# A change to a kernel

A Trainium2 kernel in Tile for eight cores. Each change is traced through the code before it is run; then its result is given, and at the end why.

## The inputs

From the reference program:

~~~python
D_MODEL = 1024
BATCH = 1
SEQ = 256
DEPTH = 2
GRID_W = 64
CTX_LEN = 256
EPS = 1e-6
N_MOD = 9
MIX_W = D_MODEL
POOL_W = MIX_W // 4
GLA_W = MIX_W // 4
ATT_W = MIX_W // 4
FNET_W = MIX_W - POOL_W - GLA_W - ATT_W
POOL_WINDOWS = (2, 4, 8, 16)
POOL_GW = POOL_W // len(POOL_WINDOWS)
GLA_HEADS = 4
GLA_DV = GLA_W // GLA_HEADS
GLA_DK = GLA_DV // 2
GLA_RANK = 16
GLA_TAU = 16.0
GLA_CHUNK = 64
ATT_HD = 64
ATT_QH = ATT_W // ATT_HD
ATT_KVH = 2
ATT_GROUP = ATT_QH // ATT_KVH
ROPE_FREQS = ATT_HD // 4
ROPE_THETA = 10000.0
Q_BLOCK = 128
FNET_HEADS = 4
FNET_HD = FNET_W // FNET_HEADS
D_FF = 2816
PROJ_SIZES = (POOL_W,
              GLA_HEADS * GLA_DK, GLA_HEADS * GLA_DK, GLA_W, GLA_RANK, GLA_RANK, GLA_W,
              ATT_QH * ATT_HD, ATT_KVH * ATT_HD, ATT_KVH * ATT_HD,
              FNET_W)
D_IN = sum(PROJ_SIZES)
kernel_name = 'hybrid_parallel_group_diffusion_block'
_drawn_inputs = setup_float32
def setup_float32(seed: int = 0) -> dict:
    key = jax.random.key(0)
    ks = jax.random.split(key, 24)
    f32 = jnp.float32
    L, D = DEPTH, D_MODEL
    def nrm(k, shape, s):
        return jax.random.normal(k, shape, f32) * s
    return {
        'x': nrm(ks[0], (BATCH, SEQ, D), 1.0),
        'c': nrm(ks[1], (BATCH, D), 1.0),
        'ctx': nrm(ks[2], (BATCH, CTX_LEN, D), 1.0),
        'c_ctx': nrm(ks[3], (D,), 1.0),
        'w_mod': nrm(ks[4], (L, D, N_MOD * D), 0.5 * D ** -0.5),
        'b_mod': nrm(ks[5], (L, N_MOD * D), 0.01),
        'norm_g': 1.0 + nrm(ks[6], (L, 3, D), 0.02),
        'ffn_wg': nrm(ks[7], (L, 2, D, D_FF), D ** -0.5),
        'ffn_wu': nrm(ks[8], (L, 2, D, D_FF), D ** -0.5),
        'ffn_wd': nrm(ks[9], (L, 2, D_FF, D), D_FF ** -0.5),
        'w_in': nrm(ks[10], (L, D, D_IN), D ** -0.5),
        'w_out': nrm(ks[11], (L, MIX_W, D), MIX_W ** -0.5),
        'pool_w': nrm(ks[12], (L, len(POOL_WINDOWS), POOL_GW, POOL_GW), POOL_GW ** -0.5),
        'pool_scale': 1.0 + nrm(ks[13], (L, POOL_W), 0.1),
        'gla_wa': nrm(ks[14], (L, 2, GLA_RANK, GLA_HEADS * GLA_DK), GLA_RANK ** -0.5),
        'gla_ba': nrm(ks[15], (L, 2, GLA_HEADS * GLA_DK), 0.1),
        'gla_norm': 1.0 + nrm(ks[16], (L, GLA_DV), 0.02),
        'att_qnorm': 1.0 + nrm(ks[17], (L, ATT_HD), 0.02),
        'att_knorm': 1.0 + nrm(ks[18], (L, ATT_HD), 0.02),
        'fnet_w': nrm(ks[19], (L, FNET_W, FNET_W), FNET_W ** -0.5),
        'final_norm': 1.0 + nrm(ks[20], (D,), 0.02),
    }
def setup_float32(seed=0):
    import zlib
    import numpy as np
    out = dict(_drawn_inputs(seed))
    spreads = {}
    factors = {'b_mod': 4.073,
     'norm_g': 5.725,
     'pool_scale': 2.929,
     'gla_ba': 8.0,
     'gla_norm': 8.0,
     'att_qnorm': 8.0,
     'att_knorm': 8.0,
     'final_norm': 2.955}
    for name, (base, spread) in spreads.items():
        noise = np.random.default_rng([zlib.crc32(name.encode()), seed]).standard_normal(out[name].shape)
        drawn = base * np.exp(spread * noise) if base else spread * noise
        out[name] = __import__('jax').numpy.asarray(drawn.astype(out[name].dtype))
    for name, factor in factors.items():
        out[name] = (out[name] * factor).astype(out[name].dtype)
    return out
def setup_inputs():
    return {k: jnp.asarray(v).astype(jnp.bfloat16) for k, v in setup_float32(0).items()}
~~~

## The kernel

This version passes the check below. Parts that the changes do not touch are left out, as marked.

~~~python
import heapq
import ml_dtypes
import numpy as np
from concourse import bass, mybir
from concourse.kernels.custom_comms.mesh import tile_mesh_einops_device
BF = mybir.dt.bfloat16
HF = mybir.dt.float16
HS = 64.0
F32 = mybir.dt.float32
I32 = mybir.dt.int32
ACT = mybir.ActivationFunctionType
ALU = mybir.AluOpType
AX = mybir.AxisListType
GROUPS = [list(range(8))]
EPS = 1e-6
EPS_HI = float(np.float32(EPS).astype(ml_dtypes.bfloat16))
EPS_LO = EPS - EPS_HI
ALLC = ("core_a", "core_b", "hbm")
FT = [(0, 128), (128, 128), (256, 96)]
STREAMS = ("C", "L")
def input_shard_spec():
    return {
# ... lines 23 to 103 left out
def kernel(tc, ins, outs, dbg=None):
# ... lines 105 to 107 left out
    with tc.sbuf_pool(name="cst", bufs=1) as cp, \
# ... lines 109 to 111 left out
        def const(shape, dt, name):
            return cp.tile(shape, dt, name=name)
        def bank(dt=F32, cols=512, parts=128):
            return pp.tile([parts, cols], dt, name="bank", tag="bank", bufs=8)
        def wtile(shape, name, bufs=2, dt=BF):
            return wp.tile(shape, dt, name=name, tag=name, bufs=bufs)
        def act(shape, dt, name, bufs=1):
            return ap.tile(shape, dt, name=name, tag=name, bufs=bufs)
        def dump(name, ap_):
            if dbg is not None:
                dbg(nc, name, ap_)
# ... lines 123 to 137 left out
        def wm_tile(k):
            l, lo, n, _ = wmods[k]
            wmods[k][3] = cp.tile([128, 8, n * 128], BF, name=f"wmod{k}", tag=f"wmod{k % 2}", bufs=1)
            return wmods[k][3]
        def wm_src(k):
            l, lo, n, _ = wmods[k]
            return ins["w_mod"][l, :, bass.ds(pid * (n * 128) + lo, n * 128)].rearrange("(c p) n -> p c n", p=128)
# ... lines 145 to 152 left out
        def mm(*args, **kw):
            last_pe[0] = nc.tensor.matmul(*args, **kw)
            return last_pe[0]
        def keep_warm(b, n, cols=256):
            for _ in range(n):
                nc.tensor.matmul(b[:, 0:cols], identh[:], big_warm[:, 0:cols], start=True, stop=True)
        def ld(out, in_):
            i = nc.sync.dma_start(out=out, in_=in_)
            if held[0] is not None:
                tc.add_manual_dep(i.ins, held[0].ins.name,
                                  mybir.DependencyInfo(mybir.DependencyClass.Sync, mybir.DependencyReason.DATA), reason="pace")
        def load_wmod(k):
            t, src = wm_tile(k), wm_src(k)
            n = 2 if wmods[k][2] == 3 else 4
            for h in range(n):
                w = 8 // n
                ld(out=t[:, w * h:w * h + w, :], in_=src[:, w * h:w * h + w, :])
                yield
# ... lines 171 to 206 left out
        def load_small():
            for dd in range(2):
                nc.scalar.dma_start(out=wa[16 * dd:16 * dd + 16, :, 32 * dd:32 * dd + 32], in_=ins["gla_wa"][:, dd].rearrange("l r k -> r l k"))
            nc.scalar.dma_start(out=ba[:], in_=ins["gla_ba"][:].rearrange("l d k -> l (d k)").unsqueeze(0))
            nc.scalar.dma_start(out=smallb[0:32, :], in_=ins["gla_norm"][:].rearrange("l v -> v l"))
            nc.scalar.dma_start(out=smallb[64:96, :], in_=ins["pool_scale"][:].rearrange("l v -> v l"))
            nc.scalar.dma_start(out=bd[0:64, :, 0:32], in_=ins["pool_w"][:, 0].rearrange("l c d -> c l d"))
            for k, name in enumerate(("att_qnorm", "att_knorm")):
                nc.scalar.dma_start(out=gq[:, :, k, :], in_=ins[name][:].partition_broadcast(128))
# ... lines 216 to 222 left out
            def cols(dst, lo, n):
                ld(out=dst, in_=w_in[:, bass.ds(lo, n) if not isinstance(lo, int) else slice(lo, lo + n)]
                                  .rearrange("(c p) n -> p c n", p=128))
# ... lines 226 to 316 left out
        def first_transposes():
            px = bank(BF, 1024)
            for c in range(8):
                nc.tensor.transpose(px[:, 64 * c:64 * c + 64], xrows[:, 128 * c:128 * c + 128], identb[0:64, 0:64])
            for s, name in enumerate(STREAMS):
                x[name] = const([128, 8, 32], F32, "x" + name)
                nc.vector.tensor_copy(x[name][:], px[:, 0:512].rearrange("p (c t) -> p c t", c=8)[:, :, 32 * s:32 * s + 32])
            pst = bank(BF, 1024)
            nc.tensor.transpose(pst[:, 0:16], stage[0:16, :], identb[0:16, 0:16])
            nc.scalar.activation(sc[:, 1, :], pst[:, 0:8], ACT.Silu)
            nc.scalar.activation(sc[:, 0, :], pst[:, 8:16], ACT.Silu)
        def gain_transposes():
            pn = bank(BF, 1024)
            nc.tensor.transpose(pn[:, 0:72], stage[:, :], identb[0:72, 0:72])
            nc.tensor.transpose(pn[:, 72:144], bst[:, 0, :], identb[0:72, 0:72])
            nc.tensor.transpose(pn[:, 144:216], bst[:, 1, :], identb[0:72, 0:72])
            nc.vector.tensor_copy(gains[:], pn[:, 0:216])
        def bmod(l):
            return gains[:, 72 + 72 * l:144 + 72 * l]
        mod = [const([128, 72, 2], F32, f"mod{l}") for l in range(2)]
        mine_copy, last_dve = [None], [None]
        def compute_mod(k):
            l, lo, n, w = wmods[k]
            pm = bank()
            for b in range(n):
                for c in range(8):
                    mm(pm[:, 2 * b:2 * b + 2], w[:, c, 128 * b:128 * b + 128], sc[:, :, c],
                                     start=c == 0, stop=c == 7)
            mine = const([128, 2 * n], F32, f"modmine{k}")
            mine_copy[0] = nc.vector.tensor_copy(mine[:], pm[:, 0:2 * n])
            allm = const([128, 8, 2 * n], F32, f"modall{k}")
            tile_mesh_einops_device(tc, allm[:], mine[:], repeat="R p f -> S p R f", replica_groups=GROUPS, stream="M")
            wmods[k][3] = allm
        def finish_mod(k):
            l, lo, n, allm = wmods[k]
            b0 = lo // 128
            nc.vector.tensor_tensor(mod[l][:, b0:b0 + 8 * n, :], allm[:].rearrange("p r (b s) -> p (r b) s", s=2),
                                    bmod(l)[:, b0:b0 + 8 * n].unsqueeze(2).broadcast_to([128, 8 * n, 2]), op=ALU.add)
        A = [const([128, 3, 8, 2], F32, f"A{l}") for l in range(2)]
        G = [const([128, 3, 8, 2], F32, f"G{l}") for l in range(2)]
        def parts(l):
            return mod[l][:].rearrange("p (j k c) s -> p j k c s", j=3, k=3)
        def scales(l, js):
            gn = gains[:, 16 + 24 * l:40 + 24 * l].rearrange("p (j c) -> p j c", j=3)[:, js]
            for k in range(js.stop - js.start):
                j = js.start + k
                last_dve[0] = nc.vector.scalar_tensor_tensor(A[l][:, j], parts(l)[:, j, 1], 1.0,
                                               gn[:, k].unsqueeze(2).broadcast_to([128, 8, 2]), op0=ALU.add, op1=ALU.mult)
        def gates(l, js):
            for j in range(js.start, js.stop):
                nc.vector.tensor_scalar(G[l][:, j], parts(l)[:, j, 2], 1.0 if j == 1 else 0.5 * HS, None, op0=ALU.mult)
        def mods(l, j, s):
            si = STREAMS.index(s)
            return A[l][:, j, :, si], parts(l)[:, j, 0, :, si]
        def gate_of(l, j, s):
            return G[l][:, j, :, STREAMS.index(s)]
        def bc_t(v8):
            return v8.unsqueeze(2).broadcast_to([128, 8, 32])
        def bc_c(v32):
            return v32.unsqueeze(1).broadcast_to([128, 8, 32])
        def rsqrt(v, tag, T, by_act):
            n = v.shape[1]
            y = act([128, n], F32, "ny" + tag)
            if by_act:
                nc.scalar.activation(y[:], v, ACT.Ln)
                yield T + 0.3
                nc.scalar.activation(y[:], y[:], ACT.Exp, scale=-0.5)
                yield T + 0.6
            else:
                h = act([128, n], I32, "nh" + tag)
                nc.vector.tensor_scalar(h[:], v.bitcast(I32), 1, None, op0=ALU.logical_shift_right)
                yield T + 0.2
                nc.vector.tensor_scalar(y[:].bitcast(I32), h[:], -1.0, 1597463007.0, op0=ALU.mult, op1=ALU.add)
                u, q = act([128, n], F32, "nu" + tag), act([128, n], F32, "nq" + tag)
                yield T + 0.4
                nc.vector.tensor_tensor(u[:], y[:], v, op=ALU.mult)
                yield T + 0.65
                nc.vector.tensor_tensor(u[:], u[:], y[:], op=ALU.mult)
                yield T + 0.9
                nc.vector.tensor_scalar(q[:], u[:], 0.375, -1.25, op0=ALU.mult, op1=ALU.add)
                yield T + 1.15
                nc.vector.tensor_tensor(u[:], u[:], q[:], op=ALU.mult)
                yield T + 1.4
                nc.vector.scalar_tensor_tensor(y[:], u[:], 1.875, y[:], op0=ALU.add, op1=ALU.mult)
                yield T + 1.6
            return y
        def norm_stats(s, T, by_act):
            sq = act([128, 8, 32], BF, "sq" + s)
            nc.scalar.activation(sq[:], x[s][:], ACT.Square)
            yield T + 0.4
            ps = bank()
            mm(ps[:, 0:32], ones2[:], epsr[:, 0:32], start=True, stop=False)
            for c in range(8):
                mm(ps[:, 0:32], onesd[:], sq[:, c, :], start=False, stop=c == 7)
            yield T + 0.8
            return (yield from rsqrt(ps[:, 0:32], s, T + 0.8, by_act))
        full, got, hids = {}, {}, {}
        SCF = 3
        def pieces(s, l, j, kind):
            return 2
        def gather(s, h, p=0, n=1):
            if p == 0:
                full[s] = []
            f = act([128, 8 // n, 8, 32], HF, f"full{n}{p}" + s)
            full[s].append(f)
            tile_mesh_einops_device(tc, f[:], h, repeat="R p c t -> S p c R t", replica_groups=GROUPS, stream=s + "AB"[p])
        begun = []
        def norm_begin(cs):
            if not begun:
                begun.extend([act([128, 8, 32], BF, "sqL"), act([128, 8, 32], F32, "xaL"), bank()])
                mm(begun[2][:, 0:32], ones2[:], epsr[:, 0:32], start=True, stop=False)
            sq, xa, ps = begun
            nc.scalar.activation(sq[:, cs], x["L"][:, cs], ACT.Square)
            nc.vector.tensor_tensor(xa[:, cs], x["L"][:, cs], mods(1, 2, "L")[0][:, cs].unsqueeze(2).broadcast_to([128, 4, 32]), op=ALU.mult)
            for c in range(cs.start, cs.stop):
                mm(ps[:, 0:32], onesd[:], sq[:, c, :], start=False, stop=c == 7)
        def norm_gather(s, l, j, T, by_act):
            a, sh = mods(l, j, s)
            if (s, l, j) == ("L", 1, 2):
                xa = begun[1]
                r = yield from rsqrt(begun[2][:, 0:32], s, T + 0.8, by_act)
            else:
                xa = act([128, 8, 32], F32, "xa" + s)
                nc.vector.tensor_tensor(xa[:], x[s][:], bc_t(a), op=ALU.mult)
                r = yield from norm_stats(s, T, by_act)
            n = pieces(s, l, j, "ag")
            w = 8 // n
            for p in range(n):
                cs = slice(w * p, w * p + w)
                nc.vector.tensor_tensor(xa[:, cs], xa[:, cs], r[:].unsqueeze(1).broadcast_to([128, w, 32]), op=ALU.mult)
                if n == 1:
                    yield T + (1.8 if by_act else 2.85)
                h = act([128, w, 32], HF, f"h{n}{p}" + s)
                nc.vector.tensor_tensor(h[:], xa[:, cs], sh[:, cs].unsqueeze(2).broadcast_to([128, w, 32]), op=ALU.add)
                gather(s, h[:], p, n)
        def scatter(s, gate, mats, T, nfill=0, npc=1, alone=False):
            w = 8 // npc
            part = [act([128, w, 8, 32], HF, f"part{npc}{p}" + s) for p in range(npc)]
            got[s] = []
            n, early = len(mats), 3
            pds = {}
            def products(oc, ks):
                if oc not in pds:
                    pds[oc] = bank()
                for k in ks:
                    lhs, rhs = mats[k]
                    mm(pds[oc][:, 0:256], lhs(oc), rhs, start=k == 0, stop=k == n - 1)
            if nfill:
                pds[0] = bank()
                keep_warm(pds[0], nfill)
            for oc in range(early):
                products(oc, range(n - 1))
            if nfill:
                pds[early] = bank()
                keep_warm(pds[early], nfill)
            yield T + 0.131 * (n - 1) * early
            for oc in range(8):
                products(oc, range(n - 1, n) if oc < early else range(n))
                yield T + 0.131 * ((n - 1) * max(early, oc + 1) + oc + 1)
                src = pds[oc][:, 0:256].rearrange("p (s t) -> p s t", s=8)
                dst = part[oc // w][:, oc % w, :, :]
                if oc % (2 if alone else 3):
                    nc.scalar.activation(dst, src, ACT.Copy, scale=gate[:, oc:oc + 1])
                else:
                    nc.vector.tensor_scalar(dst, src, gate[:, oc:oc + 1], None, op0=ALU.mult)
                if oc % w == w - 1:
                    g = act([128, 8, w, 32], HF, f"got{npc}{oc // w}" + s)
                    got[s].append(g)
                    tile_mesh_einops_device(tc, g[:], part[oc // w][:],
                                            rearrange="R p c S t -> S p R c t", replica_groups=GROUPS, stream=s + "AB"[oc // w])
        def reduce_dve(s, T):
            n = len(got[s])
            w = 8 // n
            for p, g in enumerate(got[s]):
                t4, t2 = act([128, 4, w, 32], HF, f"t4{p}" + s), act([128, 2, w, 32], HF, f"t2{p}" + s)
                t1 = act([128, w, 32], F32, f"t1{p}" + s)
                nc.vector.tensor_tensor(t4[:], g[:, 0:4], g[:, 4:8], op=ALU.add)
                nc.vector.tensor_tensor(t2[:], t4[:, 0:2], t4[:, 2:4], op=ALU.add)
                nc.vector.tensor_tensor(t1[:], t2[:, 0], t2[:, 1], op=ALU.add)
                cs = slice(w * p, w * p + w)
                nc.vector.tensor_tensor(x[s][:, cs], x[s][:, cs], t1[:], op=ALU.add)
                yield T + 1.1 * (p + 1)
        def reduce_add(s, T, nfill=0, after=None, late=1.1):
            n = len(got[s])
            xs, c = x[s][:].rearrange("p c t -> p (c t)"), 256 // n
            for p, g in enumerate(got[s]):
                ps = bank()
                keep_warm(ps, nfill if p else 0)
                for r in range(8):
                    mm(ps[:, 0:c], identh[:], g[:, r, :, :].rearrange("p c t -> p (c t)"), start=r == 0, stop=r == 7)
                if p and after is not None:
                    after(slice(0, 4))
                if p == n - 1:
                    yield T + late
                cs = slice(c * p, c * p + c)
                nc.vector.tensor_tensor(xs[:, cs], xs[:, cs], ps[:, 0:c], op=ALU.add)
            if after is not None:
                after(slice(4, 8))
            yield T + 1.5
        fin = []
        def final_begin(cs):
            xa, xs = act([128, 4, 32], F32, f"xf{cs.start}"), x["L"][:, cs]
            sq = act([128, 4, 32], BF, f"sqf{cs.start}")
            nc.scalar.activation(sq[:], xs, ACT.Square)
            nc.vector.tensor_tensor(xa[:], xs, final_g[:, cs].unsqueeze(2).broadcast_to([128, 4, 32]), op=ALU.mult)
            if not fin:
                fin.extend([[bank(parts=32) for _ in range(4)], bank(parts=32)])
                mm(fin[1][:, 0:1], epsr[:, 0:32], ones2[:, 0:1], start=True, stop=False)
            for c in range(4):
                mm(fin[1][:, 0:1], sq[:, c, :], onesd[:, 0:1], start=False, stop=cs.start + c == 7)
            for c in range(4):
                nc.tensor.transpose(fin[0][(cs.start + c) // 2][:, 128 * (c % 2):128 * (c % 2) + 128], xa[:, c, :], ident32)
        def ffn(s, l, j, T):
            wg, wu, wd = ffnw[l, j]
            hid, h = act([128, 3, 256], HF, "hid" + s), full[s]
            for f, (lo, m) in enumerate(FT):
                pg = bank()
                if f == 0 and (l, j) == (1, 1):
                    keep_warm(pg, 12)
                pu = pg[0:m, 256:512]
                if f == 0 and (l, j) == (1, 1):
                    pu = bank()[0:m, 0:256]
                    for cs in (range(4), range(4, 8)):
                        for o, w in ((pg[0:m, 0:256], wg), (pu, wu)):
                            for c in cs:
                                mm(o, w[:, c, lo:lo + m], flat(h, c), start=c == 0, stop=c == 7)
                for g, w in ((0, wg), (1, wu)) if (f, l, j) != (0, 1, 1) else ():
                    for c in range(8):
                        mm(pg[0:m, 256 * g:256 * g + 256], w[:, c, lo:lo + m], flat(h, c), start=c == 0, stop=c == 7)
                    yield T + 2.3 * f + 1.15 * g + (0.75 if f == 2 and g == 1 else 1.15)
                sg = act([128, 256], F32, "sg" + s)
                nc.scalar.activation(sg[0:m, :], pg[0:m, 0:256], ACT.Silu)
                nc.vector.scalar_tensor_tensor(hid[0:m, f, :], sg[0:m, :], 1.0 / HS, pu, op0=ALU.mult, op1=ALU.mult)
            yield T + 7.1
            gate = gate_of(l, 0 if j == 0 else 2, s)
            yield from scatter(s, gate, [(lambda oc, f=f, m=m: wd[0:m, f, 128 * oc:128 * oc + 128], hid[0:m, f, :])
                                         for f, (lo, m) in enumerate(FT)], T + 7.1, 0, pieces(s, l, j, "ffn"), (l, j) == (1, 1))
            R = T + (11.9 if (s, j) == ("L", 0) else 13.4)
            yield R
            if (s, l, j) in [('C', 1, 0), ('L', 1, 0), ('C', 0, 1), ('L', 0, 1)]:
                yield from reduce_dve(s, R + 0.0)
            else:
                yield from reduce_add(s, R, 3 if (l, j) == (1, 1) else 0, final_begin if (l, j) == (1, 1) else None)
            dump(f"x{l}{'ac'[j]}{s}", x[s])
        def flat(h, c):
            k = 8 // len(h)
            return h[c // k][:, c % k, :, :].rearrange("p r t -> p (r t)")
        FILL0 = {"C": 0, "L": 1}
        kt_keep, vv_keep = {}, {}
        big = {}
        for k, shp, dt in (("cn", [128, 2, 256], BF), ("sn", [128, 2, 256], BF), ("pool", [128, 2, 256], BF), ("mask", [128, 768], BF),
                           ("dec", [128, 12 * 128 + 4], HF), ("sel", [128, 256], HF), ("half", [128, 2], F32)):
            big[k] = const(shp, dt, "big_" + k)
        def load_big():
            ld(out=big["dec"][:], in_=consts["dec"][:])
            yield
            ld(out=big["mask"][:], in_=consts["mask"][:])
            ld(out=big["sel"][:], in_=consts["sel"][bass.ds(half * 128, 128), :])
            ld(out=big["half"][:], in_=consts["half"][bass.ds(half * 128, 128), :])
            yield
            ld(out=big["cn"][:], in_=consts["cn"][:].rearrange("(t p) n -> p t n", p=128))
            ld(out=big["sn"][:], in_=consts["sn"][:].rearrange("(t p) n -> p t n", p=128))
            ld(out=big["pool"][:], in_=consts["pool"][:].rearrange("h a b -> (h a) b")[bass.ds(head * 256, 256), :]
                              .rearrange("(t p) n -> p t n", p=128))
            yield
        rTs = {s: const([128, 256], HF, "rT" + s) for s in STREAMS}
        dup = const([128, 128], HF, "dup")
        nc.gpsimd.memset(dup[64:128, :], 0.0)
        for q in range(4):
            rows = slice(64 + 32 * (q // 2), 96 + 32 * (q // 2))
            nc.gpsimd.tensor_copy(dup[rows, 32 * q:32 * q + 32], identh[rows, rows])
        onesh = const([1, 128], HF, "onesh")
        nc.vector.memset(onesh[:], 1.0)
        ys = {s: const([128, 256], HF, "y" + s) for s in STREAMS}
        y2s = {s: const([128, 2, 128], HF, "y2" + s) for s in STREAMS}
        for s in STREAMS:
            nc.vector.memset(ys[s][32:64, :], 0.0)
            nc.vector.memset(y2s[s][64:128], 0.0)
        kz = {s: const([128, 2, 2, 64], HF, "kz" + s) for s in STREAMS}
        for s in STREAMS:
            nc.vector.memset(kz[s][:], 0.0)
        kz = {s: const([128, 2, 2, 64], HF, "kz" + s) for s in STREAMS}
        for s in STREAMS:
            nc.vector.memset(kz[s][:], 0.0)
        state = const([64, 9, 64], F32, "state")
        nc.vector.memset(state[:, 0, :], 0.0)
        def mix(s, l, with_out, T):
            m = mixw[l]
            wc, wt, h = m["wc"], m["wt"], full[s]
            lat = s == "L"
            def fill(b, n):
                keep_warm(b, n if l == 1 else n * FILL0[s] // 2)
            def cm(dst, lo, n):
                for c in range(8):
                    mm(dst, wc[:, c, lo:lo + n], flat(h, c), start=c == 0, stop=c == 7)
            def tm(t, cs=range(8)):
                for c in cs:
                    mm(p4v[:, t, :], flat(h, c)[:, 128 * t:128 * t + 128], wt[:, c, :], start=c == 0, stop=c == 7)
            p3 = bank()
            fill(p3, (8 if l == 0 else 0) if lat else 4)
            cm(p3[:, 0:256], 0, 128)
            yield T + 0.9
            rT = rTs[s]
            nc.scalar.copy(rT[:], p3[:, 0:256])
            p4 = bank()
            p4v = p4[:].rearrange("p (t n) -> p t n", t=2)
            front = lat and l == 1
            tm(0, range(4 if front else 8))
            yield T + (1.2 if front else 1.5)
            pz = bank()
            for t in range(2):
                mm(pz[:, 64 * t:64 * t + 64], rT[0:32, 128 * t:128 * t + 128], m["wa"], start=True, stop=False)
                mm(pz[:, 64 * t:64 * t + 64], onesh[:], m["ba"], start=False, stop=True)
            if with_out:
                eo = act([64, 256], F32, "eo" + s)[32:64, :]
                nc.gpsimd.tensor_scalar(eo, rT[32:64, :], 3e4, -43.0, op0=ALU.min, op1=ALU.max)
            p2, e0, e2, qk, kh = [None], act([128, 256], HF, "e0" + s), act([128, 256], F32, "e2" + s), act([128, 256], HF, "qk" + s), act([64, 256], HF, "kh" + s)
            qs = [act([64, 256], dt, f"qt{k}" + s) for k, dt in enumerate((BF, HF))]
            ks = [act([64, 256], dt, f"kt{k}" + s) for k, dt in enumerate((BF, HF))]
            def do_p2():
                p2[0] = bank()
                mm(p2[0][:, 0:256], dup[64:128, :], rT[64:128, :], start=True, stop=True)
            def do_qk():
                nc.scalar.activation(qk[:], p2[0][:, 0:256], ACT.Copy, scale=vec[:, 0:1])
            def do_e0():
                lo = 0 if with_out else 64
                nc.scalar.activation(e0[lo:128, :], pe0[lo:128, 0:256], ACT.Exp)
            def do_e2():
                nc.scalar.activation(e2[:], pe0[:, 256:512], ACT.Exp)
            def do_kh():
                nc.vector.tensor_tensor(kh[:], e0[64:128, :], qk[64:128, :], op=ALU.mult)
            def do_qs():
                nc.vector.scalar_tensor_tensor(qs[0][:], e2[0:64, :], 1e16, qk[0:64, :], op0=ALU.min, op1=ALU.mult)
            def do_ks():
                nc.vector.scalar_tensor_tensor(ks[0][:], e2[64:128, :], 1e16, qk[64:128, :], op0=ALU.min, op1=ALU.mult)
            if l == 1:
                do_p2()
            if front:
                tm(0, range(4, 8))
            yield T + 1.75
            ab = act([128, 128], F32, "ab" + s)
            if not with_out:
                tm(1, range(3))
                yield T + 3.2
            tm(1, range(0 if with_out else 3, 8))
            if not with_out:
                T += 2.8
            yield T + 1.8
            nc.scalar.activation(ab[:], pz[:, 0:128], ACT.Abs)
            yield T + 2.2
            nc.scalar.activation(ab[:], ab[:], ACT.Exp, scale=-1.0)
            yield T + 2.55
            nc.scalar.activation(ab[:], ab[:], ACT.Ln, bias=1.0)
            if front:
                do_qk()
            yield T + 2.7
            if l == 0:
                do_p2()
            yield T + 2.9
            ls = act([128, 128], HF, "ls" + s)
            nc.vector.scalar_tensor_tensor(ls[:], pz[:, 0:128], 0.0, ab[:], op0=ALU.min, op1=ALU.subtract)
            sq = act([128, 2, 128], F32, "asq" + s)
            nc.scalar.activation(sq[:], p4v[:, :, 0:128], ACT.Square)
            yield T + 3.2
            vv = act([128, 2, 128], HF, "vv" + s)
            vv_keep[s] = vv
            nc.scalar.copy(vv[:], p4v[:, :, 128:256])
            ss = act([128, 4], F32, "ass" + s)
            nc.vector.tensor_reduce(ss[:], sq[:].rearrange("p t (k d) -> p (t k) d", k=2), axis=AX.X, op=ALU.add)
            yield T + 3.5
            dmat = big["dec"][:, 0:1536].rearrange("p (g l i) -> p g l i", g=4, l=3)
            dtot = big["dec"][:, 1536:1540]
            pe0, pe1 = bank(), bank() if with_out else None
            for lv in range(3 if with_out else 1):
                for g in (2, 3, 0, 1) if with_out else (2, 3):
                    for t in range(2):
                        lt = ls[:, 64 * t + 32 * (g % 2):64 * t + 32 * (g % 2) + 32]
                        rows = slice(32 * g, 32 * g + 32)
                        dst = pe1[rows, 128 * t:128 * t + 128] if lv == 2 else pe0[rows, 256 * lv + 128 * t:256 * lv + 128 * t + 128]
                        mm(dst, lt, dmat[:, g, lv, :], start=True, stop=True, tile_position=(0, 32 * g))
                if lv == 0:
# ... lines 698 to 752 left out
            if with_out:
# ... lines 754 to 756 left out
                for o, a, b in ((qs[1], e1[0:64, :], qk[0:64, :]), (ks[1], e1[64:128, :], qk[64:128, :]), (q0, e0[0:64, :], qk[0:64, :])):
                    i = nc.gpsimd.tensor_tensor(o[:], a, b, op=ALU.mult)
                    if lat:
                        tc.add_manual_dep(i.ins, rot.ins.name, mybir.DependencyInfo(mybir.DependencyClass.Sync, mybir.DependencyReason.DATA),
# ... lines 761 to 802 left out
            def state_step(c):
                nc.vector.scalar_tensor_tensor(state[:, base + c + 1, :], state[:, base + c, :], dec[:, c:c + 1], kvv[:, c, :],
                                               op0=ALU.mult, op1=ALU.add)
            state_step(0)
            yield T + 6.1
            qkT = act([64, 384], HF, "qkT" + s)
            nq = 384 if with_out else 256
            nc.scalar.copy(qkT[:, 0:nq], pq[0:64, 0:nq])
            kt_keep[s] = qkT
            if not with_out:
                for c in range(1, 4):
                    yield T + 6.1 + 0.33 * c
                    state_step(c)
                return
            if l == 0:
                do_qs()
            state_step(1)
            yield T + 6.3
            pg = bank()
            for t in range(2):
                mm(pg[:, 96 * t:96 * t + 96], un[:, 128 * t:128 * t + 128], m["bd"], start=True, stop=True)
            yield T + 6.5
            if l == 0:
                do_ks()
            state_step(2)
            gg = act([128, 2, 96], HF, "gg" + s)
            nc.scalar.copy(gg[:].rearrange("p t n -> p (t n)"), pg[:, 0:192])
            yield T + 6.6
            srcs = ["L", "C"] if lat else ["C"]
            nk = 256 * len(srcs)
            psc = bank()
            fill(psc, 1)
            for i, so in enumerate(srcs):
                mm(psc[:, 256 * i:256 * i + 256], qkT[:, 256:384], kt_keep[so][:, 0:256], start=True, stop=True)
            nc.scalar.activation(eo, eo, ACT.Exp, scale=-1.0)
            yield T + 6.8
            state_step(3)
            yield T + 7.0
            nm = act([128, 1], F32, "nm" + s)
            nc.vector.tensor_reduce(nm[:], psc[:, 0:nk], axis=AX.X, op=ALU.max, negate=True)
            sb = act([64, 4, 64], HF, "sb" + s)
            nc.scalar.copy(sb[0:32, :, :], state[0:32, base:base + 4, :])
            nc.scalar.copy(sb[32:64, :, :], state[32:64, base:base + 4, :][:, ::-1, :])
            half_q = lambda a, dd: a.rearrange("p (c h i) -> p c h i", h=2, i=32)[:, :, 1 - dd, :]
            pas = [bank(), bank()]
            for dd in range(2):
                dk = slice(32 * dd, 32 * dd + 32)
                for t in range(2):
                    cols = slice(128 * t, 128 * t + 128)
                    mm(pas[dd][:, cols], ks[0][dk, cols], qs[0][dk, cols], start=True, stop=True)
            for dd in range(2):
                dk = slice(32 * dd, 32 * dd + 32)
                for t in range(2):
                    cols = slice(128 * t, 128 * t + 128)
                    mm(pas[dd][:, 256 + 64 * t:320 + 64 * t], ks[1][dk, cols], half_q(qs[1][dk, cols], dd), start=True, stop=True)
            py = bank()
            for t in range(2):
                mm(py[64:96, 0:256], gg[:, t, 0:32], big["pool"][:, t, :], start=t == 0, stop=t == 1, tile_position=(0, 64))
            for t in range(2):
                mm(py[96:128, 0:256], gg[:, t, 32:64], big["cn"][:, t, :], start=t == 0, stop=False, tile_position=(0, 96))
                mm(py[96:128, 0:256], gg[:, t, 64:96], big["sn"][:, t, :], start=False, stop=t == 1, tile_position=(0, 96))
            yield T + 7.5
            ams = []
            for dd in range(2):
                a = act([128, 384], HF, f"am{dd}" + s)
                nc.vector.tensor_tensor(a[:], pas[dd][:, 0:384], big["mask"][:, 384 * dd:384 * dd + 384], op=ALU.mult)
                ams.append(a)
            yield T + 7.7
            pr = act([128, 512], HF, "pr" + s)
            den = act([128, 1], F32, "den" + s)
            nc.scalar.activation(pr[:, 0:nk], psc[:, 0:nk], ACT.Exp, bias=nm[:], accum_out=den[:])
            yield T + 7.75
            nc.vector.reciprocal(den[:], den[:])
            dg = act([128, 128], HF, "dg" + s)
            nc.vector.tensor_scalar(dg[:], identh[:], den[:], None, op0=ALU.mult)
            yield T + 7.8
            nc.scalar.activation(eo, eo, ACT.Ln, bias=1.0)
            nc.scalar.activation(eo, eo, ACT.Exp, scale=-1.0)
            nc.gpsimd.tensor_tensor(eo, eo, rT[32:64, :], op=ALU.mult)
            yield T + 7.9
            po = bank()
            fill(po, 2)
            for c in range(4):
                mm(po[0:64, 64 * c:64 * c + 64], sb[:, c, :], q0[:, 64 * c:64 * c + 64], start=c == 0, stop=False,
                   skip_group_check=True)
            for dd in range(2):
                for t in range(2):
                    dst = po[0:64, 128 * t:128 * t + 128]
                    mm(dst, vv[:, t, 64:128], ams[dd][:, 128 * t:128 * t + 128], start=False, stop=False, skip_group_check=True)
                    mm(half_q(dst, dd), vv[:, t, 64:128], ams[dd][:, 256 + 64 * t:320 + 64 * t], start=False, stop=t == 1 and dd == 1,
                       skip_group_check=True)
            y = ys[s]
            if l == 0:
                nc.scalar.activation(y[64:128, :], py[64:128, 0:256], ACT.Copy, scale=m["small"][64:128, 0:1])
            yield T + 8.4
            ppt = bank()
            for k in range(nk // 128):
                mm(ppt[:, 128 * k:128 * k + 128], pr[:, 128 * k:128 * k + 128], dg[:], start=True, stop=True)
            yield T + 8.6
            osq = act([64, 256], BF, "osq" + s)
            nc.scalar.activation(osq[:], po[0:64, 0:256], ACT.Square)
            yield T + 8.9
            prT = act([128, 512], HF, "prT" + s)
            nc.scalar.copy(prT[:, 0:nk], ppt[:, 0:nk])
            yield T + 9.0
            pss = bank()
            fill(pss, 3 if l == 0 else 0)
            mm(pss[0:32, 0:256], ones64[:], osq[:], start=True, stop=True)
            yield T + 9.3
            rs = act([32, 256], F32, "rs" + s)
            nc.scalar.activation(rs[:], pss[0:32, 0:256], ACT.Ln, bias=eps_ap[0:32])
            yield T + 9.4
            pat = bank()
            fill(pat, 1)
            for k in range(nk // 128):
                mm(pat[0:64, 0:128], vv_keep[srcs[k // 2]][:, k % 2, 0:64],
                   prT[:, 128 * k:128 * k + 128], start=k == 0, stop=k == nk // 128 - 1)
            og = act([32, 256], F32, "og" + s)
            if l == 1:
                yield T + 9.6
                nc.vector.tensor_tensor(og[:], po[0:32, 0:256], eo, op=ALU.mult)
            yield T + 10.0
            y2 = y2s[s]
            nc.vector.tensor_tensor(y2[0:64], pat[0:64, 0:128].unsqueeze(1).broadcast_to([64, 2, 128]),
                                    big["half"][0:64, :].unsqueeze(2).broadcast_to([64, 2, 128]), op=ALU.mult)
            yield T + 10.2
            nc.scalar.activation(rs[:], rs[:], ACT.Exp, scale=-0.5)
            if l == 1:
                nc.scalar.activation(y[64:128, :], py[64:128, 0:256], ACT.Copy, scale=m["small"][64:128, 0:1])
            if l == 0:
                nc.vector.tensor_tensor(og[:], po[0:32, 0:256], eo, op=ALU.mult)
            yield T + 10.6
            nc.vector.scalar_tensor_tensor(y[0:32, :], rs[:], m["small"][0:32, 0:1], og[:], op0=ALU.mult, op1=ALU.mult)
            dump(f"y{l}{s}", y)
            wo, wo2 = m["wo"], m["wo2"]
            yield from scatter(s, gate_of(l, 1, s), [(lambda oc: wo2[:, 128 * oc:128 * oc + 128], y2[:].rearrange("p q t -> p (q t)")),
                                                     (lambda oc: wo[:, 128 * oc:128 * oc + 128], y[:])], T + 10.7, SCF if l == 1 else 2 * FILL0[s], pieces(s, l, 1, "mix"), l == 1)
            R = T + MIX - (6.2 if lat else 6.2)
            yield R
            if (s, l) in []:
                yield from reduce_dve(s, R + 0.0)
                return
            yield from reduce_add(s, R, 3 if l == 1 else 0, norm_begin if l == 1 else None, 1.1 if lat else 1.1)
            dump(f"x{l}b{s}", x[s])
        FFN, MIX, LAG = 21.6, 22.0, 10.8
        def table(T, name):
            yield T
            nc.scalar.preload_act_table_set(name)
        def stream(s):
            lat = s == "L"
            T = 22.0 + (LAG if lat else 0.0)
            yield T
            for l in range(2):
                yield from ffn(s, l, 0, T)
                T += FFN
                yield from norm_gather(s, l, 1, T - (8.1 if lat else 6.65), lat)
                if not lat and l == 0:
                    T += 2.0 + 0
                if l == 1 and not lat:
                    yield T
                    yield from mix(s, l, False, T)
                    return
                T -= 2.4 if lat and l == 0 else 2.0
                yield T
                yield from mix(s, l, True, T)
                T += MIX + (2.4 if lat and l == 0 else 0.0)
                yield from norm_gather(s, l, 2, T - (6.6 if lat and l == 0 else 4.8 if l else 4.8), not lat or l == 1)
                yield T
                yield from ffn(s, l, 1, T)
                T += FFN
                if l == 0:
                    yield from norm_gather(s, 1, 0, T - 6.65, False)
                    yield T
            pfs, pr = fin
            r = act([32, 1], F32, "rF")
            nc.scalar.activation(r[:], pr[:, 0:1], ACT.Ln)
            nc.scalar.activation(r[:], r[:], ACT.Exp, scale=-0.5)
            every = [cp.tile([32, 8, 512], BF, name=f"every{n}", tag=("wmod1", "wmod0")[n], bufs=1) for n in range(2)]
            for n in range(2):
                rows = act([32, 512], BF, f"rows{n}")
                nc.vector.tensor_scalar(rows[:, 0:256], pfs[2 * n][:, 0:256], r[:], None, op0=ALU.mult)
                nc.scalar.activation(rows[:, 256:512], pfs[2 * n + 1][:, 0:256], ACT.Copy, scale=r[:])
                tile_mesh_einops_device(tc, every[n][:], rows[:], repeat="R p f -> S p R f", replica_groups=GROUPS, stream="L" + "AB"[n])
            for n in range(2):
                (nc.sync, nc.scalar)[n].dma_start(out=outs[0][0][:, 512 * n:512 * n + 512].rearrange("(r p) f -> p r f", p=32), in_=every[n][:])
        def chain(*gens):
            for g in gens:
                yield from g
        def take(g, n):
            for _ in range(n):
                yield next(g, None)
        def loads():
            mix0, cst = load_mix(0), load_big()
            pieces = chain(load_wmod(1), take(mix0, 6), take(cst, 1), mix0, cst, load_ffn(0, 1), load_wmod(2), load_wmod(3),
                           load_ffn(1, 0), load_mix(1), load_ffn(1, 1))
            for T, n, dt in ((22.3, 4, .9), (26.6, 7, .9), (34.8, 5, .9), (48.3, 3, .9), (50.6, 6, .5), (59.5, 3, .6), (67.0, 4, .9), (77.5, 6, .9), (88.0, 6, .9), (98.5, 8, .9), (110.0, 9, .9)):
                for k in range(n):
                    yield T + dt * k
                    held[0] = last_pe[0]
                    next(pieces, None)
            for _ in pieces:
                pass
        def side():
            yield 29.0
            prep_mix(0)
            yield 31.0
            prep_mix(1)
            yield 33.0
            compute_mod(1)
            yield 36.6
            finish_mod(1)
            scales(0, slice(1, 3))
            yield 40.2
            gates(0, slice(1, 3))
            yield 42.0
            p = prep_out(0)
            for t in (43.4, 43.45, 66.9):
                next(p)
                yield t
            compute_mod(2)
            yield 76.0
            compute_mod(3)
            yield 79.0
            finish_mod(2)
            scales(1, slice(0, 1))
            yield 79.5
            gates(1, slice(0, 1))
            yield 90.0
            finish_mod(3)
            scales(1, slice(1, 3))
            gates(1, slice(1, 3))
            yield 109.0
            p = prep_out(1)
            for t in (112.05, 117.8, 120.55, 130.0):
                next(p)
                yield t
        ET = mybir.EngineType
        with tc.manual_schedule(engines={ET.PE, ET.Activation, ET.DVE, ET.SP}):
            first_transposes()
            sq = act([128, 2, 8, 32], BF, "sq2")
            for k, s in enumerate(STREAMS):
                nc.scalar.activation(sq[:, k], x[s][:], ACT.Square)
            ps = bank()
            mm(ps[:, 0:64], ones2[:], epsr[:], start=True, stop=False)
            for c in range(8):
                mm(ps[:, 0:64], onesd[:], sq[:, :, c, :], start=False, stop=c == 7)
            compute_mod(0)
            held[0] = mine_copy[0]
            for _ in range(2):
                next(first_ffn, None)
            gain_transposes()
            load_small()
            gen = rsqrt(ps[:, 0:64], "2", 0.0, False)
            while True:
                try:
                    next(gen)
                except StopIteration as e:
                    rstd = e.value
                    break
            xns = {}
            for k, s in enumerate(STREAMS):
                xns[s] = act([128, 8, 32], F32, "xa" + s)
                nc.vector.tensor_tensor(xns[s][:], x[s][:], bc_c(rstd[:, 32 * k:32 * k + 32]), op=ALU.mult)
            finish_mod(0)
            scales(0, slice(0, 1))
            for k, s in enumerate(STREAMS):
                a, sh = mods(0, 0, s)
                xn = xns[s]
                for p in range(2):
                    cs = slice(4 * p, 4 * p + 4)
                    nc.vector.tensor_tensor(xn[:, cs], xn[:, cs], a[:, cs].unsqueeze(2).broadcast_to([128, 4, 32]), op=ALU.mult)
                    h = act([128, 4, 32], HF, f"h2{p}" + s)
                    held[0] = nc.vector.tensor_tensor(h[:], xn[:, cs], sh[:, cs].unsqueeze(2).broadcast_to([128, 4, 32]), op=ALU.add)
                    gather(s, h[:], p, 2)
                if s == "C":
                    for _ in first_ffn:
                        pass
                    ld(out=c32[:], in_=const32[:])
            gates(0, slice(0, 1))
            for l in range(2):
                nc.vector.memset(wos[l][32:64, :], 0.0)
                nc.vector.memset(wo2s[l][64:128, :], 0.0)
            warm = bank()
            for _ in range(12):
                mm(warm[:], identh[:], big_warm[:], start=True, stop=True)
            todo, n = [], 0
            gens = [stream("C"), stream("L"), loads(), side(), table(40.3, "natural_log_exp_and_others"),
                    table(65.0, "silu_and_others"), table(105.6, "natural_log_exp_and_others"),
                    table(138.5, "silu_and_others"), table(150.2, "natural_log_exp_and_others")]
            for g in gens:
                heapq.heappush(todo, (next(g), n, g))
                n += 1
            while todo:
                t, k, g = heapq.heappop(todo)
                t2 = next(g, None)
                if t2 is not None:
                    heapq.heappush(todo, (t2, k, g))
~~~

## The check

Each version is built for the chip and then run in the instruction-level simulator with its race detector on. The run must end, and the outputs must be finite and agree with the reference within bounds. A version can fail by a data race, a semaphore race, a deadlock, NaN or inf, wrong values, a read of memory that it has not written, or a refusal by the build. The simulator fills memory that was never written with NaN and refuses most reads of bytes that still belong to an earlier tile. Tile gives a tile its slot at its first write; tiles of one tag take their slots in the order in which the code first writes them, while other ready work may be reordered; a deadlock over slots is found when the kernel is built.

## Change 1, to the kernel above

~~~diff
--- before.py
+++ after.py
@@ -495,7 +495,7 @@
                 nc.vector.tensor_tensor(t1[:], t2[:, 0], t2[:, 1], op=ALU.add)
                 cs = slice(w * p, w * p + w)
                 nc.vector.tensor_tensor(x[s][:, cs], x[s][:, cs], t1[:], op=ALU.add)
-                yield T + 1.1 * (p + 1)
+                yield T + 0.6 * (p + 1)
         def reduce_add(s, T, nfill=0, after=None, late=1.1):
             n = len(got[s])
             xs, c = x[s][:].rearrange("p c t -> p (c t)"), 256 // n
@@ -554,7 +554,7 @@
             R = T + (11.9 if (s, j) == ("L", 0) else 13.4)
             yield R
             if (s, l, j) in [('C', 1, 0), ('L', 1, 0), ('C', 0, 1), ('L', 0, 1)]:
-                yield from reduce_dve(s, R + 0.0)
+                yield from reduce_dve(s, R + -1.4)
             else:
                 yield from reduce_add(s, R, 3 if (l, j) == (1, 1) else 0, final_begin if (l, j) == (1, 1) else None)
             dump(f"x{l}{'ac'[j]}{s}", x[s])
@@ -940,7 +940,7 @@
             R = T + MIX - (6.2 if lat else 6.2)
             yield R
             if (s, l) in []:
-                yield from reduce_dve(s, R + 0.0)
+                yield from reduce_dve(s, R + -1.4)
                 return
             yield from reduce_add(s, R, 3 if l == 1 else 0, norm_begin if l == 1 else None, 1.1 if lat else 1.1)
             dump(f"x{l}b{s}", x[s])
~~~

### Trace

1. Hunk 1, in `reduce_dve`: the yield after each piece becomes `T + 0.6 * (p + 1)` instead of `T + 1.1 * (p + 1)`. Hunk 2, in `ffn`: the call becomes `reduce_dve(s, R + -1.4)`; it covers (C,1,0), (L,1,0), (C,0,1), (L,0,1). Hunk 3, in `mix`: the same argument inside `if (s, l) in []`. No tile, tag, shape, bank, semaphore or index is altered; only numbers yielded to the heap change.

2. What does a yielded number do? The driver runs `t, k, g = heapq.heappop(todo)`, `t2 = next(g, None)`, then pushes `(t2, k, g)`. The number decides which generator is traced next, hence the program order across streams under `tc.manual_schedule` on PE, Activation, DVE and SP. Within one generator the order is fixed by its code. A yielded value smaller than the current time is legal for a heap: the generator is simply popped next.

3. Hunk 3 first closes by its own guard: `(s, l) in []` is false for every s and l, so that call is never reached.

4. Run the numbers for C, l=0, j=1. C starts at T=22.0; after ffn 0, T=43.6; `T += 2.0 + 0` gives 45.6; `T -= 2.0` gives 43.6; `T += MIX` gives 65.6. In ffn, T=65.6, R=65.6+13.4=79.0. `yield R` stays, so the first piece's adds are still traced at 79.0. The next yield was 80.1 and becomes 79.0-1.4+0.6=78.2; the last was 81.2 and becomes 78.8. So both pieces are traced at once at 79.0. Then `norm_gather(s, 1, 0, T - 6.65, False)` with T=87.2 starts its first stamps: `norm_stats` yields 80.95. Before, it began at 81.2; now it begins about 79.0.

5. Does that earlier norm reach data not yet produced? It calls `mods(1, 0, "C")`, which reads `A[1][:, 0]` and `parts(1)[:, 0, 0]`. Writers: `finish_mod(2)` and `scales(1, slice(0, 1))` in `side`. When are they traced? `yield 76.0`, `compute_mod(3)`, `yield 79.0`, `finish_mod(2)`, `scales(1, slice(0, 1))`, `yield 79.5`. So the side event is at 79.0 exactly, the same stamp as R.

6. Tie order needs care. Heap entries are `(t, k, g)`: C has k=0, side has k=3. At equal 79.0 C pops first. But floating point matters: T=22.0+21.6=43.6, +2.0=45.6, -2.0=43.6, +22.0=65.6, +13.4=79.0, each up to rounding of about 1e-14. Whether R is slightly above or below 79.0 decides the tie. In doubles near 64 the spacing is 1.4e-14; an R one step above 79.0 would put side first.

7. Suppose C pops first. It traces piece 0, pushes 78.2, which is below side's 79.0, pops again, traces piece 1, pushes 78.8, pops again, enters `norm_gather`: `a, sh = mods(l, j, s)` and `nc.vector.tensor_tensor(xa[:], x[s][:], bc_t(a), op=ALU.mult)`. That reads `A[1][:, 0]`, never written at this point in program order. `A` is a `const` tile, without a memset in the printed lines. The dependency tracking sees no earlier writer, so DVE would read unwritten bytes.

8. Settle the rounding. 22.0+21.6: 21.6 has spacing 3.6e-15, 43.6 has spacing 7.1e-15. 21.6 in double is 21.60000000000000142; the sum 43.60000000000000142 is rounded to the grid point nearest 43.6, which is also Python's 43.6. Adding 2.0 gives 45.6 and subtracting 2.0 returns the same, all one binade. Adding 22.0 crosses 64 to a grid of 1.42e-14: 65.6 nearest is 65.59999999999999432, and 43.60000000000000142+22 = 65.60000000000000142, whose neighbours are 65.59999999999999432 and 65.60000000000000853, a tie to within the shown digits, resolved to even.

9. Those two candidates are 65.6 at 0.6·2^46 fractions: 65.6·2^46 = 4616282441816474.0 or so; 13.4 is 13.40000000000000036. Lower candidate sum: 78.99999999999999468, neighbours 78.99999999999998579 and 79.0, nearest 79.0. Upper candidate sum: 79.00000000000000889, nearest 79.0142e-13 step, i.e. 79.0+1.42e-14. The tie parity decides: 65.6·2^46 lies near 0.6 of a unit; 2^46 mod 5 = 4, so 328·2^46/5 has remainder 328·4 mod 5 = 2, fraction 0.4, the lower integer being (328·2^46-2)/5. 328·2^46 is even and so divided it stays even: the lower candidate is even. Ties-to-even gives the lower, so R is 79.0 and C, k=0, pops before side.

10. The other calls: L,(0,1) runs about 10 µs later, after side at 79.0; C,(1,0) and L,(1,0) read `A[1][:, 1]` from `scales(1, slice(1, 3))` at 90.0, with R past 100. These close.

11. Forecast: in the passing version C resumed at 80.1 and 81.2, after side; now the stamps 78.2 and 78.8 let C read `A[1][:, 0]` before its only writer is traced. A read of never-written memory is met first; NaN downstream is the alternative label.

Verdict before the run: it reads memory that it has not written, or goes out of bounds (chance of passing: 8 in 100).

### Result

The version read memory that it had not written, or went out of bounds.

~~~text
concourse.bass_interp.WorkerFailure: Worker process crashed during simulation: 3 (exit code 1), 8 (exit code 1)
Worker 3 raised RuntimeError: Attempt to read data for sbuf tensor A1_161 (id: 35) accessed memory that's uninitialized
(The other workers' errors are in this exception's `raised`, and on stderr.)
~~~

## Trying a fix

Step 7 found this fault: the message's A1_161, read uninitialized on worker 3 and named at its head for workers 3 and 8, is `A[1]`. A repair must trace `finish_mod(2)` and `scales(1, slice(0, 1))` before C resumes at 79.0; stamping `side` at 78.9 does so and keeps the change.

~~~diff
--- before.py
+++ after.py
@@ -1023,5 +1023,5 @@
             yield 76.0
             compute_mod(3)
-            yield 79.0
+            yield 78.9
             finish_mod(2)
             scales(1, slice(0, 1))
~~~

At 78.9 `side` writes `mod[1]` and `A[1][:, 0]` before C's `mods(1, 0, "C")` at 79.0. L reads the same columns from 89.8, and the reads of `A[1][:, 1]` come after 100, past 90.0, so no second read is early. The remaining risk is the changed order itself: C's `norm_stats` bank is first written amid L's `ffn`, but few banks are live there, so a slot deadlock looks unlikely. Chance of passing: 88 in 100.

The patched version passed the check.

The run confirms that the read now follows its writer and that the new bank order builds and runs without deadlock; a chip was not tried. The patch cures the fault and gives up nothing of the change. Two readings were too strong: of "named at its head for workers 3 and 8", the head names only those crashed workers, and the tensor stands in worker 3's line; "must trace" overlooks that a stamp above 79.0 before C's `norm_gather` would also do.

## Why change 1 failed

The deciding rule comes from the code: the heap's stamps set the order in which instructions are traced, and a read traced before its writer has no dependency to wait on. Before the change, C's stamps 80.1 and 81.2 put the read after `side`. After it, C wins the tie at 79.0 with k=0, and its stamps 78.2 and 78.8 let it reach the read before `side` is popped. A chip would multiply by whatever SBUF held there, so the result would be wrong (not run).

The trace in hindsight. The forecast was right. Steps 4 to 9 decided it. Step 9's rounding conclusion holds (R is exactly 79.0), but three of its figures are false. "4616282441816474.0 or so" should be 4616189618054758.4; "near 0.6 of a unit" should be 0.4, as the step itself then computes; "79.0142e-13 step" should be 79.0 + 1.42e-14. Its opening "65.6 at 0.6·2^46 fractions" is wrong too: the two candidates lie 0.4 of a unit of 2^-46 below 65.6 and 0.6 of one above. The failing run bears out the tie order that step 6 left open. Step 10's closures recount correctly: R is 89.8 for L (0,1), 100.6 for C (1,0) and 109.9 for L (1,0). Step 5's naming of `finish_mod(2)` as the writer of `parts(1)` rests on left-out lines, the entries of `wmods`; the writer of `A[1][:, 0]` is printed. No second fault showed: the patched version passed.

To carry over. When a change moves the stamps of a time-ordered trace such as this heap, recompute every stamp between a tile's writer in one generator and its reader in another, ties and their tie-break included.
